# A change to a kernel

A Trainium2 kernel in raw Bass. Each change is traced through the code before it is run; then its result is given, and at the end why.

## The inputs

From the reference program:

~~~python
D_MODEL = 2048
BATCH = 1
SEQ = 256
DEPTH = 1
CHUNK = 64
QBLOCK = 128
EPS = 1e-6
MLA_HEADS = 8
MLA_NOPE = 128
MLA_ROPE = 64
MLA_V = 128
MLA_QK = MLA_NOPE + MLA_ROPE
Q_LORA = 512
KV_LORA = 256
ROPE_THETA = 10000.0
DSA_HEADS = 8
DSA_HD = 128
IDX_HEADS = 16
IDX_HD = 64
DSA_TOPK = 256
REL_BUCKETS = 32
REL_MAX_DIST = 128
PEER_HEADS = 8
PEER_NKEYS = 128
PEER_EXPERTS = PEER_NKEYS * PEER_NKEYS
PEER_DKEY = 256
PEER_TOPK = 16
MIX_WIDTH = MLA_HEADS * MLA_V + DSA_HEADS * DSA_HD
IN_SPLITS = (Q_LORA, KV_LORA, MLA_ROPE,
             DSA_HEADS * DSA_HD, DSA_HEADS * DSA_HD, DSA_HEADS * DSA_HD,
             IDX_HEADS * IDX_HD, IDX_HD, IDX_HEADS)
IN_WIDTH = sum(IN_SPLITS)
IN_OFFSETS = tuple(int(o) for o in np.cumsum(IN_SPLITS)[:-1])
kernel_name = "hybrid_mla_dsa_peer_block"
_drawn_inputs = setup_inputs
def setup_inputs(seed: int = 0) -> dict:
    key = jax.random.key(seed)
    ks = jax.random.split(key, 20)
    f32 = jnp.float32
    def nrm(k, shape, scale):
        return jax.random.normal(k, shape, f32) * scale
    def gain(k, shape):
        return 1.0 + 0.01 * jax.random.normal(k, shape, f32)
    return {
        "x": nrm(ks[0], (BATCH, SEQ, D_MODEL), 1.0),
        "g_attn": gain(ks[1], (DEPTH, D_MODEL)),
        "w_in": nrm(ks[2], (DEPTH, D_MODEL, IN_WIDTH), D_MODEL ** -0.5),
        "g_cq": gain(ks[3], (DEPTH, Q_LORA)),
        "g_ckv": gain(ks[4], (DEPTH, KV_LORA)),
        "w_uq": nrm(ks[5], (DEPTH, Q_LORA, MLA_HEADS * MLA_QK), Q_LORA ** -0.5),
        "w_ukv": nrm(ks[6], (DEPTH, KV_LORA, MLA_HEADS * (MLA_NOPE + MLA_V)), KV_LORA ** -0.5),
        "g_mla_q": gain(ks[7], (DEPTH, MLA_QK)),
        "g_mla_k": gain(ks[8], (DEPTH, MLA_QK)),
        "g_dsa_q": gain(ks[9], (DEPTH, DSA_HD)),
        "g_dsa_k": gain(ks[10], (DEPTH, DSA_HD)),
        "rel_bias": nrm(ks[11], (REL_BUCKETS, DSA_HEADS), 0.5),
        "w_o": nrm(ks[12], (DEPTH, MIX_WIDTH, D_MODEL), MIX_WIDTH ** -0.5),
        "g_ffn": gain(ks[13], (DEPTH, D_MODEL)),
        "w_pq": nrm(ks[14], (DEPTH, D_MODEL, PEER_HEADS * PEER_DKEY), D_MODEL ** -0.5),
        "sub_keys": nrm(ks[15], (DEPTH, PEER_HEADS, 2, PEER_NKEYS, PEER_DKEY // 2), (PEER_DKEY // 2) ** -0.5),
        "u_tab": nrm(ks[16], (DEPTH, PEER_EXPERTS, D_MODEL), D_MODEL ** -0.5),
        "v_tab": nrm(ks[17], (DEPTH, PEER_EXPERTS, D_MODEL), PEER_HEADS ** -0.5),
    }
def setup_inputs(seed=0):
    import zlib
    import numpy as np
    out = dict(_drawn_inputs(seed))
    spreads = {}
    factors = {'g_cq': 8.0,
     'g_ckv': 7.848,
     'g_mla_q': 8.0,
     'g_mla_k': 8.0,
     'g_dsa_q': 41.918,
     'g_dsa_k': 42.111,
     'g_ffn': 24.16,
     'rel_bias': 6.302}
    for name, (base, spread) in spreads.items():
        noise = np.random.default_rng([zlib.crc32(name.encode()), seed]).standard_normal(out[name].shape)
        drawn = base * np.exp(spread * noise) if base else spread * noise
        out[name] = __import__('jax').numpy.asarray(drawn.astype(out[name].dtype))
    for name, factor in factors.items():
        out[name] = (out[name] * factor).astype(out[name].dtype)
    return out
~~~

## The kernel

This version passes the check below. Parts that the changes do not touch are left out, as marked.

~~~python
import math
from contextlib import ExitStack
import concourse.bass as bass
import numpy as np
from concourse import mybir
def build_block(nc, io):
    F32 = mybir.dt.float32
    F32R = mybir.dt.float32r
    U32 = mybir.dt.uint32
    BF16 = mybir.dt.bfloat16
    ALU = mybir.AluOpType
    ACT = mybir.ActivationFunctionType
    AX = mybir.AxisListType.X
    ds = bass.ds
    P = 128
    SEQ, D = io["x"].shape
    TT = SEQ // P
    KD = D // P
    IN_W = io["w_in"].shape[1]
    QL, CKV, ROPE = 512, 256, 64
    NH, NOPE, HD = 8, 128, 128
# ... lines 22 to 24 left out
    TOPK, NKEY = 16, 128
# ... lines 26 to 35 left out
    UNIT = 1024
# ... lines 37 to 44 left out
    XW = D // NX
# ... lines 46 to 49 left out
    N_DN = SEQ - P
    NRING, NROW = 4, 6
    N_PICK = NH * TOPK
# ... lines 53 to 57 left out
    with ExitStack() as ctx:
        def sb(name, shape, dt=F32):
            return ctx.enter_context(nc.sbuf_tensor(name, shape, dt))
        def sem(name):
            return ctx.enter_context(nc.semaphore(name))
# ... lines 63 to 73 left out
        acts = sb("acts", [P, NKEY * SEQ])
# ... lines 75 to 79 left out
        ident = sb("ident", [P, P])
# ... lines 81 to 87 left out
        ps = ctx.enter_context(nc.psum_tensor("ps", [P, 8, 512], F32))
# ... lines 89 to 130 left out
        A_HF = NKEY * N_DN
        A_HS = A_HF + KD * N_DN
        A_ACC = A_HS + D
        A_ROW = A_ACC + D
        A_SCORE = A_ROW + 2 * D
        A_LIST = A_SCORE + TT * D
        A_TK = NKEY * SEQ - HOT
        assert A_LIST + 4 * NKEY <= A_TK
        hF = region(A_HF, KD * N_DN).rearrange("p (k t) -> p k t", k=KD)
        hs = region(A_HS, D)
        acc = region(A_ACC, D)
        row = [region(A_ROW + D * i, D) for i in range(2)] + [late[:, (2 + i) * D:(3 + i) * D] for i in range(4)]
        x2 = [acc, region(A_WU, D)]
# ... lines 144 to 147 left out
        subk = region(A_SUBK, 16 * NKEY).rearrange("p (c n) -> p c n", c=16)
        expert_no, used_sum = region(A_LIST, NKEY), region(A_LIST + NKEY, NKEY)
        unit_rows, value_rows = region(A_LIST + 2 * NKEY, NKEY).bitcast(U32), region(A_LIST + 3 * NKEY, N_PICK).bitcast(U32)
        ring = [raw_all[:, 2 * UNIT * i:2 * UNIT * i + 2 * UNIT] for i in range(2)] + [late[:, 2 * UNIT * i:2 * UNIT * i + 2 * UNIT] for i in range(2)]
        first_units = [region(2 * UNIT * i, 2 * UNIT) for i in range(2)]
        idx = sel[:, 0:N_PICK].bitcast(U32)
        w_sp = sel[:, N_PICK:2 * N_PICK]
        a_sel = sel[:, 2 * N_PICK:3 * N_PICK]
        assert A_TK + 1504 <= NKEY * SEQ
        A_ONES = FIRST_G * N_DN
# ... lines 158 to 163 left out
        pair16 = lambda at: region(A_TK + 1280 + at, 32).rearrange("p (f j) -> p f j", f=2)
# ... lines 165 to 167 left out
        hot0 = [at[:, 0:8 * P].rearrange("p (t f n) -> p t f n", t=4, f=2) for at in (hot_a, hot_b)]
        hot1 = [at[:, 8 * P:HOT].rearrange("p (t n) -> p t n", t=4) for at in (hot_a, hot_b)]
        gate_part = [gate_hi[:, :].bitcast(F32), slotT[:, 2, :]]
        assert A_TK <= NKEY * SEQ - HOT
        def gate_sums(par):
            return ps[:, 4 + 2 * par:6 + 2 * par, :].rearrange("p b (t f e) -> p (b t) f e", t=2, f=2)
        acts_c = [region(N_DN * c, N_DN) for c in range(NKEY)]
        acts_e = region(0, NKEY * N_DN).rearrange("p (e t) -> p e t", t=N_DN)
        x_rest, o_rest = region(0, D), region(D, D)
        outT = region(2 * D, KD * N_DN).rearrange("p (k t) -> p k t", k=KD)
# ... lines 178 to 187 left out
        raw_ready = [sem(f"raw_ready{i}") for i in range(NRAW)]
        hi_done, lo_done, piece_used = sem("hi_done"), sem("lo_done"), sem("piece_used")
        xT_in = [sem(f"xT_in{i}") for i in range(KD // 2)]
        x_in = [sem(f"x_in{i}") for i in range(NX)]
        const_in, gain_in, mask_in, wu_in = sem("const_in"), sem("gain_in"), sem("mask_in"), sem("wu_in")
        hot_in, vec_mm, vec_ready, vec_out, bias_in = sem("hot_in"), sem("vec_mm"), sem("vec_ready"), sem("vec_out"), sem("bias_in")
        x_back, subk_in, x2_done, x2_stored, x2_back = sem("x_back"), sem("subk_in"), sem("x2_done"), sem("x2_stored"), sem("x2_back")
        x_sq, x_sum, x_root, rs_ready, diag_done = sem("x_sq"), sem("x_sum"), sem("x_root"), sem("rs_ready"), sem("diag_done")
        xT_mm, hThi_done, hTlo_done = sem("xT_mm"), sem("hThi_done"), sem("hTlo_done")
        proj_done, c_root, cn_done = sem("proj_done"), sem("c_root"), sem("cn_done")
        side_mm, side_done = sem("side_mm"), sem("side_done")
        sq_done, ss_done, h_root, tok_ready, acc_done = sem("sq_done"), sem("ss_done"), sem("h_root"), sem("tok_ready"), sem("acc_done")
        first_hi, first_lo = sem("first_hi"), sem("first_lo")
        logit_mm, logit_done, exp_done, prob_done = sem("logit_mm"), sem("logit_done"), sem("exp_done"), sem("prob_done")
        pT_mm, pT_done, y_mm, yhi_done, ylo_done = sem("pT_mm"), sem("pT_done"), sem("y_mm"), sem("yhi_done"), sem("ylo_done")
        qr_done, score_mm, score_done = sem("qr_done"), sem("score_mm"), sem("score_done")
        head_step, slot_ready, cexp_done, slot_done = sem("head_step"), sem("slot_ready"), sem("cexp_done"), sem("slot_done")
        slotT_mm, slotT_done, ones_set, applied = sem("slotT_mm"), sem("slotT_done"), sem("ones_set"), sem("applied")
        gelu_done, hot_eq, hot_done, gate_mm, low_out, gated = sem("gelu_done"), sem("hot_eq"), sem("hot_done"), sem("gate_mm"), sem("low_out"), sem("gated")
        unit_in = [sem(f"unit_in{i}") for i in range(NRING)]
        first_in = [sem(f"first_in{i}") for i in range(2)]
        value_in = [sem(f"value_in{i}") for i in range(NRING)]
# ... lines 210 to 218 stand in the diff
        kv_h = [kv[b].rearrange("p (h d) -> p h d", h=NH) for b in range(TT)]
        qm_h = [qm[b].rearrange("p (h d) -> p h d", h=NH) for b in range(TT)]
        def head_blocks(src, off, g):
            return [src[:, off + 128 * (4 * g + i):off + 128 * (4 * g + i) + 128] for i in range(4)]
        def nope_blocks(src, g):
            return [src[:, 4 * g + i, 0:NOPE] for i in range(4)]
        W_IN_ORDER = [0, 1, 7, 8, 9, 2, 3, 4, 5, 6]
        SLOTS = 8 * (N_IN - 2) + 16
        LATENT_T = {2: (0, 1, 2, 3), 3: (4, 5)}
# ... lines 228 to 235 left out
        for b, slots in ((0, (18, 19, 20)), (1, (21, 24, 22))):
            t = slice(b * P, b * P + P)
# ... lines 238 to 242 left out
        for b, slot_no in ((0, 26), (1, 28)):
            t = slice(b * P, b * P + P)
# ... lines 245 to 247 left out
        for b in range(TT):
            t = slice(b * P, b * P + P)
# ... lines 250 to 265 left out
        N_EARLY = sum(g[0] < DOTS_AT for g in groups)
        SIDE_DOT = SIDE_T + N_EARLY
        SIDE_T2 = SIDE_DOT + DOTS
        SIDE_END = SIDE_T2 + len(groups) - N_EARLY
        def side_bank(x):
            return 4 + x % 4
        NT = 4
        def norm_bank(k):
            return 4 + k % NT
# ... lines 275 to 287 stand in the diff
            if g < 2:
# ... lines 289 to 296 stand in the diff
        @block.sync
        def _(sp):
            def load(u, j, src):
                if not (isinstance(u, int) and u < NRAW):
                    sp.wait_ge(lo_done, u * 2 - 2 * (NRAW - 1))
                dst = raw[j % NRAW][:, 0:src.free_size()]
                if len(src.shape) == 3:
                    dst = dst.rearrange("p (k n) -> p k n", k=src.shape[1])
                sp.dma_start(dst, src).then_inc(raw_ready[j % NRAW], 16)
            win = io["w_in"].rearrange("(k p) n -> p k n", p=P)
            for n in range(8):
                k = slice(2 * n, 2 * n + 2)
                if n:
                    sp.dma_start(xT[:, k, :], io["xT"][:, k, :]).then_inc(xT_in[n], 16)
                load(n, n, win[:, k, 0:512])
            sp.dma_start(ident[:, :], io["ident"]).then_inc(const_in, 16)
            sp.dma_start(eps[:, :], io["eps"]).then_inc(const_in, 16)
            for j in range(8):
                load(8 + j, j, win[:, 2 * j:2 * j + 2, 512:1024])
            with sp.Fori(7, N_IN - 1) as n:
                for j in range(8):
                    load(n * 8 + (j - 40), j, win[:, 2 * j:2 * j + 2, ds(n * 512, 512)])
            for j in range(8):
                load(32 + j, j, win[:, 2 * j:2 * j + 2, 512 * (N_IN - 1):IN_W])
            with sp.Fori(2, 7) as n:
                for j in range(8):
                    load(n * 8 + (24 + j), j, win[:, 2 * j:2 * j + 2, ds(n * 512, 512)])
            wo = io["w_o"].rearrange("(k p) n -> p k n", p=P)
            for group in range(2):
                with sp.Fori(0, D // 512) as n:
                    for j in range(4):
                        k = 8 * group + 2 * j
                        load(n * 4 + (B_WO + 16 * group + j), j, wo[:, k:k + 2, ds(n * 512, 512)])
            def u_unit(v):
                return io["u_tab"][ds(v * P, P), :]
            with sp.Fori(0, U_PQ // 8) as i:
                for j in range(4):
                    load(i * 4 + (B_PQ + j), j, io["w_pq"][ds(i * (4 * P) + j * P, P), :])
            sp.wait_ge(piece_used, 2 * B_PQ + 2)
            for j in range(2):
                sp.dma_start(first_units[j], u_unit(j)).then_inc(first_in[j], 16)
            with sp.Fori(U_PQ // 8, U_PQ // 4) as i:
                for j in range(4):
                    load(i * 4 + (B_PQ + j), j, io["w_pq"][ds(i * (4 * P) + j * P, P), :])
            for j in range(2):
                sp.wait_ge(lo_done, 2 * (B_U + 2 * j + 1) - 2 * (NRAW - 1))
                sp.dma_start(ring[j], u_unit(NRING + j)).then_inc(unit_in[j], 16)
            sp.wait_ge(piece_used, 2 * B_U)
            for j in range(2, NRING):
                sp.dma_start(ring[j], u_unit(j)).then_inc(unit_in[j], 16)
            sp.wait_ge(unit_used, 3)
            sp.dma_start(ring[2], u_unit(NRING + 2)).then_inc(unit_in[2], 16)
            with sp.Fori(2, NKEY // NRING) as i:
                for j in range(0, NRING, 2):
                    sp.wait_ge(unit_used, i * NRING + (j + 1 - NRING))
                    sp.dma_start(ring[j], u_unit(i * NRING + j)).then_inc(unit_in[j], 16)
            def v_unit(u):
                sp.wait_ge(unit_used, NKEY + u + 1 - NRING)
                sp.dma_start(ring[u % NRING], io["v_tab"][u * P:u * P + P, :]).then_inc(unit_in[u % NRING], 16)
            for u in (0, 2, *range(NRING, V_FULL)):
                v_unit(u)
            sp.wait_ge(x2_stored, 16)
            for n in range(4):
                sp.wait_ge(unit_used, NKEY + 24 + 16 * n)
                cols = slice(512 * n, 512 * n + 512)
                sp.dma_start(x_rest[:, cols], io["x2_scratch"][:, cols]).then_inc(x2_back, 16)
# ... lines 363 to 369 stand in the diff
            sp.wait_ge(x2_stored, 16)
            sp.wait_ge(vec_out, 16)
        @block.gpsimd
        def _(pool):
            pool.dma_start(acts[0:32, A_BIAS:A_BIAS + 512], io["bucket_hot"]).then_inc(hot_in, 16)
            pool.dma_start(acts[0:32, A_BIAS + 512:A_BIAS + 520], io["rel_bias"]).then_inc(hot_in, 16)
            pool.wait_ge(piece_used, 1)
            pool.dma_start(iota[:, :], io["iota"]).then_inc(mask_in, 16)
            pool.dma_start(early[:, 1280:1408], io["rope_tab"]).then_inc(mask_in, 16)
            pool.dma_start(early[:, 512:1024], io["chunk_mask"]).then_inc(mask_in, 16)
            pool.dma_start(early[:, 1408:1536], io["rope_gain"].to_broadcast([P, 128])).then_inc(mask_in, 16)
            x_cols, x_rows = acts[:, 0:TT * D].rearrange("p (b d) -> p b d", b=TT), io["x"].rearrange("(b p) d -> p b d", p=P)
            for n in range(NX):
                pool.wait_ge(piece_used, 2 * n + 2)
                cols = slice(n * XW, n * XW + XW)
                pool.dma_start(x_cols[:, :, cols], x_rows[:, :, cols]).then_inc(x_in[n], 16)
# ... lines 386 to 391 left out
            pool.dma_start(io["bias_scratch"], acts[0:8, A_VEC:A_VEC + 512].unsqueeze(1).to_broadcast([8, SKEW, 512])).then_inc(vec_out, 16)
            pool.wait_ge(vec_out, 16)
            for b in range(TT):
                for p in range(0, P, SKEW):
                    first = SEQ - 1 - b * P - p
                    src = bass.AP(io["bias_scratch"].tensor, first, [[511, SKEW], [512 * SKEW, NH], [1, SEQ]])
# ... lines 398 to 403 left out
            pool.dma_start(row[1], io["g_row"].to_broadcast([P, D])).then_inc(gain_row_in, 16)
# ... lines 405 to 407 left out
            def gather(r):
                kind, n = ROWS[r]
# ... lines 410 to 417 left out
                if r >= NROW:
                    pool.wait_ge(row_used, r + 1 - NROW)
                if kind == "u":
                    pool.indirect_dma_start(row[r % NROW], None, io["u_rows"], bass.IndirectOffsetOnAxis(ap=idx[:, n:n + 1], axis=0)).then_inc(row_in[r % NROW], 16)
                else:
                    pool.indirect_dma_start(row[r % NROW], None, io["v_tab"], bass.IndirectOffsetOnAxis(ap=value_rows[:, n:n + 1], axis=0),
                                            bounds_check=LAST_ROW, oob_is_err=False).then_inc(row_in[r % NROW], 16)
            def gathers(first, end):
                for r in range(first, end):
                    gather(r)
            gathers(0, NROW)
            pool.wait_ge(score_done, 2 * NH)
            pool.wait_ge(x2_stored, 16)
            pool.memset(region(A_ONES, NKEY * N_DN - A_ONES), 1.0).then_inc(ones_set, 1)
            gathers(NROW, ROWS_U)
            done = ROWS_U
            for u in range(V_FULL, NKEY):
                for k, (first, end) in enumerate(UNIT_GROUPS):
                    if u == first:
                        pool.wait_ge(unit_ready, k + 1)
                pool.wait_ge(unit_used, NKEY + u + 1 - NRING)
                pool.indirect_dma_start(ring[u % NRING], None, io["v_tab"], bass.IndirectOffsetOnAxis(ap=unit_rows[:, u:u + 1], axis=0),
                                        bounds_check=LAST_ROW, oob_is_err=False).then_inc(value_in[u % NRING], 16)
                end = ROWS_U + (len(ROWS) - ROWS_U) * (u + 1 - V_FULL) // (NKEY - V_FULL)
# ... lines 442 to 444 left out
        def _(act):
# ... lines 446 to 451 left out
            def split_hi(u, j, w=PIECE):
                act.wait_ge(raw_ready[j % NRAW], (u - j % NRAW) * (16 // NRAW) + 16)
                for half in range(2):
                    if not (isinstance(u, int) and 2 * u + half < NPART):
                        act.wait_ge(piece_used, u * 2 + (half + 1 - NPART))
                    nc.scalar.activation(whi[(2 * j + half) % NPART][:, 0:w], raw[j % NRAW][:, half * w:half * w + w], ACT.Copy).then_inc(hi_done, 1)
            def norm_square(nth, xs, junk_to, b, n):
# ... lines 459 to 462 left out
                cols = slice(n * XW, n * XW + XW)
                nc.scalar.activation(junk_to[b][:, cols], xs[b][:, cols], ACT.Square, accum_out=ss_part[:, b, n:n + 1]).then_inc(x_sq, 1)
# ... lines 465 to 491 left out
            def exps(j):
                S = P * (JOBS[j][2] + 1)
# ... lines 494 to 499 left out
            def probT_out(j):
                S = P * (JOBS[j][2] + 1)
# ... lines 502 to 504 left out
                nc.scalar.activation(probT[j % 2][:, 0:2 * S], ps[:, 6, 0:2 * S], ACT.Copy).then_inc(pT_done, 1)
            def y_out(j):
# ... lines 507 to 510 left out
                nc.scalar.activation(dst, ps[:, 7, 0:256].rearrange("p (h t) -> p h t", h=2), ACT.Copy).then_inc(yhi_done, 1)
# ... lines 512 to 530 left out
            for s in range(SLOTS):
                split_hi(16 + s, s, width(W_IN_ORDER[s // 8 + 2]) if s < 8 * (N_IN - 2) else PIECE)
                if s in FIRST_AT:
                    for k in range(2 * FIRST_AT.index(s), 2 * FIRST_AT.index(s) + 2):
                        act.wait_ge(piece_used, 16 * (N_IN - 1) + k + 1)
                        nc.scalar.activation(hT_hi[:, k, :], y_first[:, k, :], ACT.Copy).then_inc(first_hi, 1)
# ... lines 537 to 571 left out
                for c in range(2 * (s - 1 - DOTS_AT), 2 * (s - 1 - DOTS_AT) + 2):
                    if 0 <= c < DOTS:
                        S = P * (c // (IH // 2) + 1)
# ... lines 575 to 613 left out
            def queries_out(c):
                act.wait_ge(piece_used, 2 * (B_PQ + PQ_UNITS.index((c, 1))) + 2)
                nc.scalar.activation(qr[:, c, :], ps[:, c % 2, 0:SEQ], ACT.Copy).then_inc(qr_done, 1)
            def scores_out(hp):
                for b in range(TT):
                    g = TT * hp + b
                    act.wait_ge(score_mm, g + 1)
                    nc.scalar.activation(score[b][:, 2 * hp:2 * hp + 2, :], ps[:, 2 + g % 4, 0:2 * P].rearrange("p (c n) -> p c n", c=2),
                                         ACT.Copy, scale=rs_x[:, b:b + 1]).then_inc(score_done, 1)
# ... lines 623 to 632 left out
            scores_out(NH - 1)
            act.wait_ge(x2_stored, 16)
            def gelu(c):
# ... lines 636 to 641 left out
                nc.scalar.activation(dst, ps[:, c % 4, 0:N_DN], ACT.Gelu).then_inc(gelu_done, 1)
            def hot_scale(g):
                act.wait_ge(hot_eq, g + 1)
                hot = hot0[g % 2]
                for k in range(4):
                    t = 4 * g + k
                    nc.scalar.activation(hot[:, k, 0, :], hot[:, k, 1, :].bitcast(F32), ACT.Copy, scale=gate_part[0][:, t:t + 1]).then_inc(hot_done, 1)
                act.wait_ge(hot_done, 8 * g + 4)
                for k in range(4):
                    t = 4 * g + k
                    nc.scalar.activation(hot[:, k, 1, :], hot[:, k, 1, :].bitcast(F32), ACT.Copy, scale=gate_part[1][:, t:t + 1]).then_inc(hot_done, 1)
            def gate_low_out(g):
# ... lines 654 to 656 left out
                nc.scalar.activation(gate_low[:, :].rearrange("p (t e) -> p t e", t=4), gate_sums(g % 2)[:, :, 1, :], ACT.Copy).then_inc(low_out, 1)
            def row_gelu(h):
                act.wait_ge(row_used, U_LAST[h] + 1)
                cols = slice(TOPK * h, TOPK * h + TOPK)
                nc.scalar.activation(a_sel[:, cols], a_sel[:, cols], ACT.Gelu).then_inc(a_done, 1)
            scale_after = {group_chunk(g) - 1: g for g in range(N_GRP)}
            low_after = {group_chunk(g): g for g in range(N_GRP)}
            def odd_unit(c):
                act.wait_ge(unit_used, c + 1 - NRING)
                src = io["u_tab"] if c < NKEY else io["v_tab"]
                act.dma_start(ring[c % NRING], src[c % NKEY * P:c % NKEY * P + P, :]).then_inc(unit_in[c % NRING], 16)
            for c in range(NKEY):
# ... lines 669 to 671 left out
                if c == FIRST_G - 4:
                    act.wait_ge(slot_ready, TT * NH)
# ... lines 674 to 676 left out
                if c in scale_after:
                    hot_scale(scale_after[c])
                for h in range(NH):
                    if c == WEIGH_AT.get(h):
                        row_gelu(h)
            def units_used(first, end):
                for u in range(first, end):
                    if u >= V_FULL + 12:
# ... lines 685 to 690 stand in the diff
                units_used(first, end)
# ... lines 692 to 701 stand in the diff
            V = nc.vector
            def link(*ins):
                for i in ins:
                    i.then_inc(dve_chain, 1)
                links[0] += len(ins)
                dve.wait_ge(dve_chain, links[0])
            def split_lo(u, j, w=PIECE):
                for half in range(2):
# ... lines 710 to 715 left out
            def norm_sum(nth):
                dve.wait_ge(x_sq, 2 * NX * (nth + 1))
                V.tensor_reduce(ss_x, ss_part, AX, ALU.add).then_inc(x_sum, 1)
# ... lines 719 to 721 left out
            def norm_lo(nth, gain, k):
                dve.wait_ge(hThi_done, nth * KD + k + 1)
                V.scalar_tensor_tensor(hT_lo[:, k, :], norm_chunk(nth, k), gains[:, gain + k:gain + k + 1],
                                       hT_hi[:, k, :].bitcast(F32), ALU.mult, ALU.subtract).then_inc(hTlo_done, 1)
# ... lines 726 to 729 left out
            for u in range(16):
                split_lo(u, u)
                for k in range(2 * u + 2, min(2 * u + 4, KD)):
                    norm_lo(0, G_ATTN, k)
                if u == 9:
                    dve.wait_ge(vec_mm, 1)
                    V.tensor_copy(acts[0:8, A_VEC:A_VEC + 512], ps[0:8, 7, :]).then_inc(vec_ready, 1)
# ... lines 737 to 740 left out
            def per_head(b, kind, n):
                return rs_h[:, b, kind, :].unsqueeze(2).to_broadcast([P, NH, n])
            tmp = [rope_tmp[i].rearrange("p (h c) -> p h c", h=NH) for i in range(4)]
            half = ROPE // 2
            TURNS = ((0, 0), (1, 1), (0, 1), (1, 0))
            def rope_products(b):
                q = qm_h[b][:, :, NOPE:QK]
                k = proj[b][:, O_KR:O_KR + ROPE]
                link(V.tensor_tensor(q, q, rope_gain[:, 0, :].unsqueeze(1).to_broadcast([P, NH, ROPE]), ALU.mult),
                     V.tensor_tensor(k, k, rope_gain[:, 1, :], ALU.mult))
                link(*[V.tensor_tensor(tmp[i], q[:, :, part * half:part * half + half],
                                       rope_tab[:, f, b, :].unsqueeze(1).to_broadcast([P, NH, half]), ALU.mult) for i, (part, f) in enumerate(TURNS)])
            def rotated_queries(b):
                qp = qpad.rearrange("p (a r d) -> p a r d", r=2, d=128)
                ops = []
                for r in range(2):
                    t4 = [t.rearrange("p (a r) c -> p a r c", r=2)[:, :, r, :] for t in tmp]
                    ops.append(V.tensor_tensor(qp[:, :, r, r * ROPE:r * ROPE + half], t4[0], t4[1], ALU.subtract))
                    ops.append(V.tensor_tensor(qp[:, :, r, r * ROPE + half:r * ROPE + ROPE], t4[2], t4[3], ALU.add))
                link(*ops)
            def rotated_keys(b):
                k, kt, rot = proj[b][:, O_KR:O_KR + ROPE], rope_tmp[0], rope_tmp[4]
                link(*[V.tensor_tensor(kt[:, i * half:i * half + half], k[:, part * half:part * half + half], rope_tab[:, f, b, :], ALU.mult)
                       for i, (part, f) in enumerate(TURNS)])
                link(V.tensor_tensor(rot[:, 0:half], kt[:, 0:half], kt[:, half:2 * half], ALU.subtract),
                     V.tensor_tensor(rot[:, half:ROPE], kt[:, 2 * half:3 * half], kt[:, 3 * half:4 * half], ALU.add))
                V.tensor_tensor(krot.rearrange("p (h d) -> p h d", h=NH), rot.unsqueeze(1).to_broadcast([P, NH, ROPE]), per_head(b, 1, ROPE), ALU.mult).then_inc(tok_ready, 1)
            def score_keys(c):
                b, pr = c // (IH // 2), c % (IH // 2)
                S = P * (b + 1)
                acc = work[b][:, 0:S]
                dve.wait_ge(side_done, SIDE_DOT + c + 1)
                for r in range(2):
# ... lines 774 to 776 left out
                    if h:
                        ins = V.scalar_tensor_tensor(acc, dot, w, acc, ALU.mult, ALU.add)
                    else:
                        ins = V.tensor_scalar(acc, dot, w, None, ALU.mult)
# ... lines 781 to 790 left out
            def logits(j):
                g, pr, b = JOBS[j]
                S = P * (b + 1)
# ... lines 794 to 797 left out
                for hh in range(2):
                    h = 2 * pr + hh
                    add = bias[b][:, h, 0:S] if g else chunk_mask[:, b, 0:S]
# ... lines 801 to 804 left out
            def normalise(j):
                S = P * (JOBS[j][2] + 1)
# ... lines 807 to 818 left out
            def residual(i):
# ... lines 820 to 825 left out
                for b in range(TT):
                    cols = x2[b][:, n * 512:n * 512 + 512]
                    V.tensor_tensor(cols, ps[:, 2 * (i % 2) + b, :], cols, ALU.add).then_inc(x2_done, 1)
            for s in range(SLOTS):
# ... lines 830 to 834 left out
                if s == 2:
                    dve.wait_ge(c_root, 2)
                    link(V.reciprocal(rs_c, rs_c))
                    for b in range(TT):
                        V.tensor_scalar(proj[b][:, O_CQ:O_CQ + QL], proj[b][:, O_CQ:O_CQ + QL], rs_c[:, b:b + 1], None, ALU.mult).then_inc(cn_done, 1)
                        V.tensor_scalar(proj[b][:, O_CKV:O_CKV + CKV], proj[b][:, O_CKV:O_CKV + CKV], rs_c[:, 2 + b:3 + b], None, ALU.mult).then_inc(cn_done, 1)
                if s == 4:
                    dve.wait_ge(mask_in, 64)
                for b in range(TT):
                    if s == ROOT_AT[b]:
                        dve.wait_ge(sq_done, 16 * (b + 1))
                        V.tensor_scalar(ss_h[:, b, 1, :], ss_h[:, b, 1, :], ss_kr[:, b:b + 1], None, ALU.add).then_inc(ss_done, 1)
                    if s == ROOT_AT[b] + 1:
# ... lines 848 to 851 left out
                        V.tensor_tensor(kn, kn, per_head(b, 1, NOPE), ALU.mult).then_inc(tok_ready, 1)
# ... lines 853 to 880 left out
                if 0 <= turn - 4 * TT < TT:
                    b = turn - 4 * TT
                    S = P * (b + 1)
# ... lines 884 to 891 left out
                if s in (ROOT2_AT, ROOT2_AT + 1):
                    b = s - ROOT2_AT
                    kd = proj[b][:, O_KD:O_VD].rearrange("p (h d) -> p h d", h=NH)
                    V.tensor_tensor(kd, kd, per_head(b, 3, HD), ALU.mult).then_inc(tok_ready, 1)
                for j, at in enumerate(JOB_AT):
                    if s == at + 1:
                        logits(j)
                for j, at in enumerate(JOB_AT):
                    if s == at + 2:
                        normalise(j)
                for j, at in enumerate(JOB_AT):
                    if s == at + 4 and JOBS[j][0]:
# ... lines 904 to 927 left out
            V.tensor_scalar(diag, ident[:, :], rs_x[:, 1:2], None, ALU.mult).then_inc(diag_done, 1)
            for k in range(0, KD, 4):
                V.tensor_tensor(hF[:, k:k + 4, :], hT_hi[:, k:k + 4, P:SEQ].bitcast(F32), hT_lo[:, k:k + 4, P:SEQ].bitcast(F32),
                                ALU.add).then_inc(hF_raw, 1)
# ... lines 932 to 936 left out
            for k in range(0, KD, 4):
                V.tensor_tensor(hF[:, k:k + 4, :], hF[:, k:k + 4, :], rs_row.unsqueeze(1).to_broadcast([P, 4, N_DN]), ALU.mult).then_inc(hF_done, 1)
# ... lines 939 to 943 left out
            def top_k(b, hp, between=lambda: None):
                i = NH * b + hp
# ... lines 946 to 959 left out
                step(V.tensor_copy(top_i, top_iu),
                     V.tensor_tensor(cand.rearrange("p (i j) -> p i j", i=TOPK), top_v[:, 0, :].unsqueeze(2).to_broadcast([P, TOPK, TOPK]),
                                     top_v[:, 1, :].unsqueeze(1).to_broadcast([P, TOPK, TOPK]), ALU.add))
# ... lines 963 to 975 left out
                between()
                step(V.tensor_tensor(pick, c_digit.unsqueeze(3).to_broadcast([P, 2, TOPK, TOPK]),
                                     iota[:, 0:TOPK].unsqueeze(1).unsqueeze(1).to_broadcast([P, 2, TOPK, TOPK]), ALU.is_equal))
                between()
                step(V.tensor_tensor(pick, pick, top_i.unsqueeze(2).to_broadcast([P, 2, TOPK, TOPK]), ALU.mult))
                between()
                for f in range(2):
                    V.tensor_reduce(slot[:, f, to:to + TOPK], pick[:, f], AX, ALU.add)
# ... lines 984 to 999 stand in the diff
                cols = slice(TOPK * h, TOPK * h + TOPK)
                link(V.tensor_tensor(w_sp[:, cols], a_sel[:, cols], w_sp[:, cols], ALU.mult))
                link(V.tensor_scalar(a_sel[:, cols], w_sp[:, cols], 0.0, SKIP, ALU.is_equal, ALU.mult))
                V.tensor_tensor(value_rows[:, cols], a_sel[:, cols], idx[:, cols], ALU.add).then_inc(value_ready, 1)
            def list_units(k):
                first, end = UNIT_GROUPS[k]
                dve.wait_ge(expert_in, 16)
                dve.wait_ge(used_done, end - V_FULL)
                link(V.tensor_scalar(used_sum[:, first:end], used_sum[:, first:end], 0.0, SKIP, ALU.is_equal, ALU.mult))
                V.tensor_tensor(unit_rows[:, first:end], used_sum[:, first:end], expert_no[:, first:end], ALU.add).then_inc(unit_ready, 1)
# ... lines 1010 to 1014 left out
            def row_numbers(h):
                cols = slice(TOPK * h, TOPK * h + TOPK)
                V.scalar_tensor_tensor(idx[:, cols], slot[:, 0, cols], float(NKEY), slot[:, 1, cols], ALU.mult, ALU.add).then_inc(idx_ready, 1)
# ... lines 1018 to 1025 left out
            V.scalar_tensor_tensor(hs, x2[0], rs_x[:, 0:1], row[1], ALU.mult, ALU.mult).then_inc(hs_ready, 1)
            dve.wait_ge(hs_ready, 1)
            for hp in range(N_AHEAD, NH):
                top_k(0, hp)
                row_numbers(hp)
                next_row(2)
            for hp in range(NH):
                top_k(1, hp)
                next_row(2)
            next_row(2)
# ... lines 1036 to 1043 left out
            def gate(g):
                if g == 0:
                    dve.wait_ge(ones_set, 1)
                    dve.wait_ge(gelu_done, FIRST_G)
# ... lines 1048 to 1053 left out
                link(V.tensor_tensor(low, low, gate_sums(g % 2)[:, :, 0, :], ALU.add))
                V.tensor_tensor(a, a, low, ALU.mult).then_inc(gated, 1)
                gates_made[0] += 1
            def apply(c):
                dve.wait_ge(gelu_done, c + 1)
# ... lines 1059 to 1062 left out
                V.tensor_tensor(acts_c[c], acts_c[c], gelu_buf[c % 2], ALU.mult).then_inc(applied, 1)
# ... lines 1064 to 1066 left out
            link(V.tensor_reduce(gate_sum[:, 0, :], gates, AX, ALU.add))
            link(V.reciprocal(gate_sum[:, 1, :], gate_sum[:, 0, :]))
            V.tensor_tensor(gates, gates, gate_sum[:, 1, :].unsqueeze(2).to_broadcast([P, TT * NH, TOPK]), ALU.mult).then_inc(slot_done, 1)
            dve.wait_ge(slot_done, 1)
            V.tensor_copy(w_sp, slot[:, 2, 0:N_PICK]).then_inc(gsp_ready, 1)
            next_row(2)
# ... lines 1073 to 1081 left out
            next_row()
# ... lines 1083 to 1085 left out
            next_row()
            gate(1)
            g = 2
            for c in range(FIRST_G + 4, NKEY):
# ... lines 1090 to 1094 left out
                    g += 1
                apply(c - 1)
                if c % 8 in (1, 4, 6):
                    next_row()
                if c == 102:
                    weigh(0)
                    weigh(1)
            assert g == N_GRP
            apply(NKEY - 1)
# ... lines 1104 to 1122 stand in the diff
            def norm_transpose(k):
                if k >= NT:
                    pe.wait_ge(hTlo_done, KD + k + 1 - NT)
                for b in range(TT):
                    ins = nc.tensor.transpose(ps[:, norm_bank(k), b * P:b * P + P], x2[b][:, k * P:k * P + P], ident[:, :])
                ins.then_inc(xT_mm, 1)
            def norm_transposes(group):
                pe.wait_ge(x2_done, 2 * (NX + group + 1))
                for k in range(4 * group, 4 * group + 4):
                    norm_transpose(k)
            def tall_unit(u, j, k0, par, w, start, stop):
                for kk in range(2):
# ... lines 1135 to 1137 left out
                    t = [slice(b * P, b * P + P) for b in range(TT)]
                    for b in range(TT):
                        mm(out[b], hT_hi[:, k, t[b]], whi[part][:, 0:w], start=start and kk == 0, stop=False)
                    for b in range(TT):
                        mm(out[b], hT_lo[:, k, t[b]], whi[part][:, 0:w], start=False, stop=False)
                    pe.wait_ge(lo_done, u * 2 + (kk + 1))
                    for b in range(TT):
                        ins = mm(out[b], hT_hi[:, k, t[b]], wlo[part][:, 0:w], start=False, stop=stop and kk == 1)
# ... lines 1146 to 1150 left out
            def up_projection(g):
# ... lines 1152 to 1158 left out
                for k in range(ks):
                    ins = mm(ps[:, bank, :], src[:, k, b * P:b * P + P], w[:, k, :], start=k == 0, stop=k == ks - 1)
                ins.then_inc(side_mm, 1)
            def indexer_dots(c):
                b, pr = c // (IH // 2), c % (IH // 2)
                S = P * (b + 1)
# ... lines 1165 to 1167 left out
                for r in range(2):
                    ins = mm(ps[:, bank, r * S:r * S + S], qiT[:, pr, b * P:b * P + P], kiT[:, r, 0:S], start=True, stop=True)
                ins.then_inc(side_mm, 1)
            def products(j):
                g, pr, b = JOBS[j]
                S = P * (b + 1)
                t = slice(b * P, b * P + P)
# ... lines 1175 to 1178 left out
                for hh in range(2):
                    h = 2 * pr + hh
                    out = ps[:, 4 + j % 2, hh * S:hh * S + S]
                    if g == 0:
                        mm(out, qTn[:, h, t], kTn[:, h, 0:S], start=True, stop=False)
                        ins = mm(out, qTr[:, h, t], kTr[:, pr, 0:S], start=False, stop=True)
                    else:
                        ins = mm(out, qdT[:, h, t], kdT[:, h, 0:S], start=True, stop=True)
                ins.then_inc(logit_mm, 1)
            def prob_transpose(j):
# ... lines 1189 to 1191 left out
                for i in range(2 * (JOBS[j][2] + 1)):
                    ins = nc.tensor.transpose(ps[:, 6, i * P:i * P + P], logit[j % 2][:, i * P:i * P + P], ident[:, :])
# ... lines 1194 to 1217 left out
            mm(ps[0:8, 7, :], acts[0:32, A_BIAS + 512:A_BIAS + 520], acts[0:32, A_BIAS:A_BIAS + 512], start=True, stop=True).then_inc(vec_mm, 1)
# ... lines 1219 to 1276 left out
            def wide_piece(pair, r, half):
# ... lines 1278 to 1281 left out
                for kk in range(4):
                    k = 8 * part + 4 * half + kk
                    w = slice(kk * P, kk * P + P)
                    mm(out, whi[piece % NPART][:, w], hT_hi[:, k, :], start=k == 0, stop=False)
                    mm(out, whi[piece % NPART][:, w], hT_lo[:, k, :], start=False, stop=False)
                pe.wait_ge(lo_done, 2 * B_PQ + piece + 1)
                for kk in range(4):
                    k = 8 * part + 4 * half + kk
                    ins = mm(out, wlo[piece % NPART][:, kk * P:kk * P + P], hT_hi[:, k, :], start=False, stop=k == KD - 1)
                ins.then_inc(piece_used, 1)
            def spread_rs():
                pe.wait_ge(diag_done, 1)
                mm(ps[:, 6, 0:P], ones, diag, start=True, stop=True).then_inc(rs_mm, 1)
            def head_scores(hp):
                pe.wait_ge(qr_done, 2 * hp + 2)
                for b in range(TT):
# ... lines 1298 to 1300 left out
                    for i in range(2):
                        c = 2 * hp + i
                        ins = mm(ps[:, 2 + g % 4, i * P:i * P + P], qr[:, c, b * P:b * P + P], subk[:, c, :], start=True, stop=True)
                    ins.then_inc(score_mm, 1)
            pe.wait_ge(x2_done, 2 * (2 * NX - 1))
            for pair in range(NH):
                for r in range(4):
                    if pair and r < 2:
                        pe.wait_ge(qr_done, 2 * pair + r - 1)
                    for half in range(2):
                        if not pair:
                            pe.wait_ge(hTlo_done, KD + 8 * (r // 2) + 4 * half + 4)
# ... lines 1313 to 1320 left out
            head_scores(NH - 1)
            pe.wait_ge(hF_done, 4)
            def u_chunk(i, q):
                if not (isinstance(i, int) and i == 0):
                    pe.wait_ge(gelu_done, i * 4 + (q - 3))
                elif q == 2:
                    pe.wait_ge(score_done, 2 * NH)
# ... lines 1328 to 1332 left out
                unit = first_units[q] if early_unit else ring[q]
                for k in range(KD):
                    ins = mm(ps[:, q, 0:N_DN], unit[:, k * P:k * P + P], hF[:, k, :], start=k == 0, stop=k == KD - 1)
                ins.then_inc(unit_used, 1)
            def slot_transposes():
                pe.wait_ge(slot_done, 1)
                for f in range(3):
                    ins = nc.tensor.transpose(ps[:, 7, f * P:f * P + P], slot[:, f, P:SEQ], ident[:, :])
                ins.then_inc(slotT_mm, 1)
            def gate_group(g, par, first):
                if not first:
                    pe.wait_ge(gated, g - 1)
                pe.wait_ge(hot_done, g * 8 + 8)
                for k in range(4):
                    at = 2 * P * (k % 2)
                    ins = mm(ps[:, 4 + 2 * par + k // 2, at:at + 2 * P], hot1[par][:, k, :], hot0[par][:, k].rearrange("p f n -> p (f n)"), start=True, stop=True)
# ... lines 1349 to 1355 left out
            slot_transposes()
            for q in range(4):
                u_chunk(FG, q)
                if q >= 2:
                    gate_group(q - 2, q - 2, True)
            with pe.Fori(FG + 1, NKEY // 4) as i:
                for q in range(4):
                    u_chunk(i, q)
# ... lines 1364 to 1373 stand in the diff
                    pe.wait_ge(unit_in[q], i * 16 + (16 * NKEY // NRING + (16 if q >= 2 else 0)))
# ... lines 1375 to 1389 stand in the diff
            pe.wait_ge(applied, NKEY - FIRST_G)
            for q in range(1, 4):
                v_chunk(0, q)
            for i in range(1, V_FULL // NRING):
                for q in range(4):
                    v_chunk(i, q)
            with pe.Fori(V_FULL // NRING, NKEY // 4 - 1) as i:
                for q in range(4):
# ... lines 1398 to 1405 stand in the diff
    nf = np.maximum(n, 1).astype(np.float32)
    large = 8 + (np.log(nf / np.float32(8)) / np.float32(math.log(16)) * np.float32(8)).astype(np.int32)
    return np.where(rel > 0, 16, 0) + np.where(n < 8, n, np.minimum(large, 15))
def shape_constants(seq):
    half, chunk, tiles = 32, 64, seq // 128
    pos = np.arange(seq)
    freqs = np.float32(10000.0) ** (np.float32(-2.0) * np.arange(half, dtype=np.float32) / np.float32(2 * half))
    ang = pos.astype(np.float32)[:, None] * freqs[None, :]
    rope = np.stack([np.cos(ang), np.sin(ang)]).reshape(2, tiles, 128, half).transpose(2, 0, 1, 3).reshape(128, -1)
# ... lines 1415 to 1418 left out
    made = {
        "ident": np.eye(128), "iota": np.tile(np.arange(128), (128, 1)), "eps": np.full((128, 1), 1e-6),
# ... lines 1421 to 1453 left out
~~~

## The check

Each version is built for the chip and then run in the instruction-level simulator with its race detector on. The run must end, and the outputs must be finite and agree with the reference within bounds. A version can fail by a data race, a semaphore race, a deadlock, NaN or inf, wrong values, a read of memory that it has not written, or a refusal by the build. The simulator fills memory that was never written with NaN and refuses most reads of bytes that still belong to an earlier tile. The race detector takes semaphore waits and drains, with what follows from them, as order. Queue order serves between TensorE's matmuls and transposes, except in the row-tile case below; on another engine it does not order a compute instruction's write after an earlier compute instruction's read, whatever the distance. It also counts as data races, when nothing orders them, two engines on one PSUM bank and 32-partition quadrant, reads included; two matmuls from different row tiles of one tiling mode into one bank and quadrant; and two Pool instructions in which different Q7 cores both read or both write the same 16 partitions, the cores being counted from each operand's start partition. A wait on an engine's compute instruction covers its earlier compute instructions. Most reads of SBUF or PSUM bytes last written under another tensor's name are refused, padding included.

## Change 1, to the kernel above

~~~diff
--- before.py
+++ after.py
@@ -210,9 +210,10 @@
         row_in = [sem(f"row_in{i}") for i in range(NROW)]
         unit_used, row_used = sem("unit_used"), sem("row_used")
         hF_done, rs_mm, rs_row_done, hF_raw, gain_row_in, hs_ready, idx_ready = sem("hF_done"), sem("rs_mm"), sem("rs_row_done"), sem("hF_raw"), sem("gain_row_in"), sem("hs_ready"), sem("idx_ready")
+        hs_moved = sem("hs_moved")
         warm_set, gsp_ready, a_done, value_ready = sem("warm_set"), sem("gsp_ready"), sem("a_done"), sem("value_ready")
         expert_in, used_done, unit_ready = sem("expert_in"), sem("used_done"), sem("unit_ready")
-        pair_mm, outT_done, outT_mm = sem("pair_mm"), sem("outT_done"), sem("outT_mm")
+        bank_mm, outT_done, outT_mm = sem("bank_mm"), sem("outT_done"), sem("outT_mm")
         out_ready, out_sent = sem("out_ready"), sem("out_sent")
         dve_chain, act_chain = sem("dve_chain"), sem("act_chain")
         JOBS = [(g, pr, b) for g in range(2) for pr in range(NH // 2) for b in range(TT)]
@@ -275,13 +276,14 @@
         def norm_chunk(nth, k):
             return ps[:, norm_bank(k), 0:SEQ] if nth else xT[:, k, :]
         N_AHEAD = 3
-        U_FIRST = 48
+        U_FIRST = N_PICK
         ROWS = [("u", n) for n in range(U_FIRST)]
         for n in range(U_FIRST, N_PICK):
             ROWS += [("u", n), ("v", n - U_FIRST)]
         ROWS += [("v", n) for n in range(N_PICK - U_FIRST, N_PICK)]
         U_LAST = [ROWS.index(("u", TOPK * h + TOPK - 1)) for h in range(NH)]
         ROWS_U = 58
+        V_ROW = [ROWS.index(("v", n)) for n in (0, N_PICK - 1)]
         WEIGH_AT = {0: 100, 1: 100, 2: 125}
         UNIT_GROUPS = [(V_FULL, 24), (24, 64), (64, NKEY)]
         def group_chunk(g):
@@ -289,8 +291,9 @@
                 return FIRST_G + 2 + g
             return FIRST_G + 2 * g
         PQ_UNITS = [(2 * (u // 4) + u % 2, u // 2 % 2) for u in range(U_PQ)]
-        def pair_bank(p):
-            return (p + 4) % 8
+        def out_bank(b):
+            return ps[:, 4 + b, :]
+        held = ps[:, 0:4, :].rearrange("p b n -> p (b n)")
         block = ctx.enter_context(nc.Block())
         def width(n):
             return LAST_W if isinstance(n, int) and n == N_IN - 1 else 512
@@ -363,7 +366,7 @@
             sp.wait_ge(row_used, 2 * N_PICK)
             sp.dma_start(io["out"][0:P, :], acc).then_inc(out_sent, 16)
             for n in range(4):
-                sp.wait_ge(out_ready, 2 * n + 2)
+                sp.wait_ge(out_ready, n + 1)
                 cols = slice(n * 512, n * 512 + 512)
                 sp.dma_start(io["out"][P:SEQ, cols], o_rest[:, cols]).then_inc(out_sent, 16)
             sp.wait_ge(out_sent, 16 * 5)
@@ -685,6 +688,9 @@
                         act.wait_ge(used_done, u - V_FULL - 11)
                     at = P * (u % 12)
                     nc.scalar.activation(early[:, at:at + P], acts_c[u], ACT.Abs, accum_out=used_sum[:, u:u + 1]).then_inc(used_done, 1)
+            act.wait_ge(gelu_done, NKEY)
+            for n in range(4):
+                nc.scalar.activation(ps[:, n, :], hs[:, 512 * n:512 * n + 512], ACT.Copy).then_inc(hs_moved, 1)
             act.wait_ge(applied, NKEY - FIRST_G)
             act.wait_ge(gated, N_GRP)
             for first, end in UNIT_GROUPS:
@@ -692,10 +698,9 @@
             for h in range(NH):
                 if h not in WEIGH_AT:
                     row_gelu(h)
-            for p in range(KD // 2):
-                act.wait_ge(pair_mm, p + 1)
-                nc.scalar.activation(outT[:, 2 * p:2 * p + 2, :], ps[:, pair_bank(p), 0:2 * N_DN].rearrange("p (k t) -> p k t", k=2),
-                                     ACT.Copy).then_inc(outT_done, 1)
+            for b in range(KD // 4):
+                act.wait_ge(bank_mm, b + 1)
+                nc.scalar.activation(outT[:, 4 * b:4 * b + 4, :], out_bank(b).rearrange("p (k t) -> p k t", k=4), ACT.Copy).then_inc(outT_done, 1)
         @block.vector
         def _(dve):
             links = [0]
@@ -984,16 +989,16 @@
                 V.tensor_scalar(slot[:, 2, to:to + TOPK], c_v, c_v[:, 0:1], None, ALU.subtract).then_inc(slot_ready, 1)
                 dve.wait_ge(slot_ready, i + 1)
             rows_done = [0]
-            def next_row(count=1):
+            def next_row(count=1, moved=False):
                 for r in range(rows_done[0], rows_done[0] + count):
                     kind, n = ROWS[r]
                     dve.wait_ge(row_in[r % NROW], 16 * (r // NROW + 1))
                     if kind == "u":
-                        V.scalar_tensor_tensor(row[r % NROW], row[r % NROW], 1.0, hs, ALU.mult, ALU.mult,
+                        V.scalar_tensor_tensor(row[r % NROW], row[r % NROW], 1.0, held if moved else hs, ALU.mult, ALU.mult,
                                                accum_out=a_sel[:, n:n + 1]).then_inc(row_used, 1)
                     else:
                         dve.wait_ge(row_used, r)
-                        V.scalar_tensor_tensor(acc, row[r % NROW], w_sp[:, n:n + 1], acc, ALU.mult, ALU.add).then_inc(row_used, 1)
+                        V.scalar_tensor_tensor(acc if r == V_ROW[1] else held, row[r % NROW], w_sp[:, n:n + 1], acc if r == V_ROW[0] else held, ALU.mult, ALU.add).then_inc(row_used, 1)
                     rows_done[0] += 1
             def weigh(h):
                 dve.wait_ge(a_done, h + 1)
@@ -1104,19 +1109,20 @@
             next_row(3)
             list_units(0)
             weigh(2)
-            next_row(8)
+            dve.wait_ge(hs_moved, 4)
+            next_row(8, True)
             list_units(1)
-            next_row(14)
+            next_row(14, True)
             list_units(2)
             for h in range(3, NH):
-                next_row(U_LAST[h] + 13 - rows_done[0])
+                next_row(U_LAST[h] + 1 - rows_done[0] + (5 if h < NH - 1 else 0), True)
                 weigh(h)
             next_row(len(ROWS) - rows_done[0])
             dve.wait_ge(x2_back, 64)
-            for p in range(KD // 2):
-                dve.wait_ge(outT_mm, p + 1)
-                cols = slice(256 * p, 256 * p + 256)
-                V.tensor_tensor(o_rest[:, cols], ps[:, pair_bank(p), 0:256], x_rest[:, cols], ALU.add).then_inc(out_ready, 1)
+            for b in range(KD // 4):
+                dve.wait_ge(outT_mm, b + 1)
+                cols = slice(512 * b, 512 * b + 512)
+                V.tensor_tensor(o_rest[:, cols], out_bank(b), x_rest[:, cols], ALU.add).then_inc(out_ready, 1)
         @block.tensor
         def _(pe):
             mm = nc.tensor.matmul
@@ -1364,10 +1370,10 @@
                     if q % 2 == 0:
                         gate_group(i * 2 + (q // 2 - 2 * FG), q // 2, False)
             pe.wait_ge(gated, N_GRP)
-            def out_transposes(p):
-                pe.wait_ge(outT_done, p + 1)
-                for k in range(2):
-                    ins = nc.tensor.transpose(ps[:, pair_bank(p), P * k:P * k + P], outT[:, 2 * p + k, :], ident[:, :])
+            def out_transposes(b):
+                pe.wait_ge(outT_done, b + 1)
+                for k in range(4):
+                    ins = nc.tensor.transpose(out_bank(b)[:, P * k:P * k + P], outT[:, 4 * b + k, :], ident[:, :])
                 ins.then_inc(outT_mm, 1)
             def v_chunk(i, q, first=False, last=False):
                 if isinstance(i, int) and i < V_FULL // NRING:
@@ -1375,15 +1381,13 @@
                 else:
                     pe.wait_ge(value_in[q], i * 16 + (16 - 16 * (V_FULL // NRING)))
                 for k in range(KD):
-                    if first and k == 8:
-                        pe.wait_ge(gelu_done, NKEY)
-                    at = N_DN * (k % 2)
-                    ins = mm(ps[:, pair_bank(k // 2), at:at + N_DN], ring[q][:, k * P:k * P + P], acts[:, ds(i * (4 * N_DN) + q * N_DN, N_DN)],
-                             start=first and k % 2 == 0, stop=last and k % 2 == 1)
-                    if last and k % 2:
-                        ins.then_inc(pair_mm, 1)
-                        if k >= 5:
-                            out_transposes(k // 2 - 2)
+                    at = N_DN * (k % 4)
+                    ins = mm(out_bank(k // 4)[:, at:at + N_DN], ring[q][:, k * P:k * P + P], acts[:, ds(i * (4 * N_DN) + q * N_DN, N_DN)],
+                             start=first and k % 4 == 0, stop=last and k % 4 == 3)
+                    if last and k % 4 == 3:
+                        ins.then_inc(bank_mm, 1)
+                    if last and k in (7, 11, 15):
+                        out_transposes(k // 4 - 1)
                 if not last:
                     ins.then_inc(unit_used, 1)
             v_chunk(0, 0, first=True)
@@ -1398,8 +1402,7 @@
                     v_chunk(i, q)
             for q in range(4):
                 v_chunk(NKEY // 4 - 1, q, last=q == 3)
-            for p in range(KD // 2 - 2, KD // 2):
-                out_transposes(p)
+            out_transposes(KD // 4 - 1)
     return nc
 def t5_bucket_of_distance(rel):
     n = np.abs(rel)
~~~

### Trace

1. Hunks in order.
- Adds semaphore `hs_moved`; renames `pair_mm` to `bank_mm`.
- `U_FIRST` goes from 48 to `N_PICK` = 128; adds `V_ROW`.
- `pair_bank` becomes `out_bank(b)` = bank 4+b; `held` is banks 0-3 as [128, 2048].
- SP: the `out_ready` wait becomes n+1.
- ACT: four copies of `hs` into banks 0-3 after `gelu_done >= NKEY`.
- ACT: `outT` copies, four of 512 columns.
- DVE `next_row`: u rows read `held` when `moved`; v rows accumulate in `held`, from `acc` and back to `acc`.
- DVE tail: wait `hs_moved >= 4`, new row counts, four adds of 512.
- PE: `out_transposes` four per bank; `v_chunk` packs four k per bank and loses the `gelu_done` wait; the tail is one `out_transposes(3)`.

2. Row list. `ROWS` is u0..u127 then v0..v127; the middle loop is empty. `U_LAST[h]` = 16h+15, `V_ROW` = [128, 255]. The length stays 256, matching `sp.wait_ge(row_used, 2 * N_PICK)`. Old `U_LAST`: 15, 31, 47, then 78 for h=3. `ROWS_U` = 58: `gathers(NROW, ROWS_U)` now covers only u rows; before, rows 49, 51 and so on were v rows waiting for `value_ready`. The waits in `gather` (410-417) are left out.

3. DVE counts. Is the first tail count negative? Old: `next_row(78 + 13 - rows_done)`. New for h=3: 63+1+5 = 69 minus `rows_done`. Rows before the tail, from printed calls: 5×2 = 10, 8×2 = 16, +2, +2, +1, +1 = 32; the c loop at three rows per 8 chunks depends on `FIRST_G`, which is left out; then +3+8+14 = 25. If `rows_done` exceeds 69, `range` is empty and `weigh(3)` follows with row 63 already done, so nothing breaks. h=4: 85, h=5: 101, h=6: 117, h=7: 127+1+0 = 128. Each `moved=True` call thus ends at or before row 128, and the last `next_row` without `moved` holds only v rows, provided `rows_done` after `next_row(14, True)` is at most 128; 57 plus at most 48 is 105.

4. Deadlock between Pool and DVE? Pool interleaves unit gathers (waits `unit_ready`, `unit_used`) with row gathers, `end = 58 + 198*(u+1-V_FULL)//(128-V_FULL)`, unchanged. `unit_ready` k+1 comes from `list_units(k)` at unchanged row counts, and up to there rows no longer need `value_ready`. V row 128 needs `value_ready` of `weigh(0)`, long done. v112 (row 240) needs `weigh(7)`, after row 127; Pool gathers in order and rows up to 127 precede it. `weigh(h)` waits `a_done >= h+1`; `row_gelu(h)` waits `row_used >= 16h+16`, met by the preceding `next_row`. ACT reaches `row_gelu(3)` after `units_used`, which needs `applied` and `gated`, both signalled before the DVE tail. No cycle there.

5. `hs_moved` cycle? ACT copies after `gelu_done >= 128`, its own count, and DVE waits after `apply(NKEY - 1)` and `list_units(0)`. `list_units(0)` waits `used_done`, produced after the copies on ACT, which depend on nothing from DVE's tail. The wait is for 4 of 4 increments from one engine, and is clean.

6. Banks 0-3 before the copies. `u_chunk` writes `ps[:, q, 0:N_DN]`; `gelu(c)` reads bank c%4. The wait `gelu_done >= NKEY` covers every gelu, whose inputs were the last u matmuls (its waits at 636-641 are left out, unchanged). So PE writes and ACT reads of banks 0-3 are over. PE no longer touches banks 0-3: `out_bank(k // 4)` is 4..7. `hs` was written by DVE under `hs_ready`; ACT has passed `row_gelu` waits on `row_used`, later DVE instructions, which cover it. The copies fill all 2048 fp32 columns, so `held` has no unwritten bytes, and fp32 is a legal write dtype.

7. Removed wait `gelu_done >= NKEY` at k=8 guarded banks 0-3 only (`pair_bank(4)` = 0). Bank 4-7 writes follow `pe.wait_ge(gated, N_GRP)`, the end of the `gate_sums` reads. Old code wrote banks 4-7 at k=0..7 under that wait, and the same banks now take k=0..15; `gate` reads `low` from `gate_low_out`, so ACT's reads precede `gated`.

8. Written-bits. First chunk: k=0 starts bank 4, columns 0-127; k=1,2,3 have `start=False` on columns 128-511, whose bits k=0 just cleared, so they overwrite. The Trainium skill's "PSUM — Partial Sum Buffer" gives this idiom: one start per bank, disjoint columns. Later chunks accumulate. Banks 5-7 follow with k=4, 8, 12.

9. Last chunk. `bank_mm` increments at k=3, 7, 11, 15. At k=7 `out_transposes(0)` waits `outT_done >= 1`: ACT copied bank 4 after `bank_mm >= 1`. k=11 gives b=1, k=15 gives b=2, the tail gives b=3. Transposes write bank 4+b only after ACT read it; DVE reads after `outT_mm >= b+1`. At k=7 `ins.then_inc(bank_mm)` comes before the call, and `not last` skips `unit_used`. `out_ready` reaches 4; SP waits n+1 for columns 512n. Shapes [P,4,128] and [P,512] agree. ACT reading bank 4 while PE writes bank 5 is a different bank.

10. Operand legality. A u row has one PSUM tensor input; its output is SBUF. A middle v row has `held` as the single PSUM input and as output, with `w_sp` a pointer scalar in SBUF. The PSUM page allows one PSUM tensor input on VectorE. The operand spans four banks; the Trainium skill's "Advanced Engine Details and Errata" states that trn2 reads several banks in one instruction. For a four-bank write the Trainium skill does not say; `gate_sums` views span two banks, so the flat view is formed as it is there. This remains a small build risk.

11. Overwriting `held` at row 128: it writes over `hs` while u rows read it? `dve.wait_ge(row_used, r)` with r=128 waits for all 128 u rows, so the write follows those reads. Rows 129..255 each wait `row_used >= r`, ordering read after write. Row 128 reads `acc` (the residual `x2[0]`) and row 255 writes `acc`; SP stores after `row_used >= 256`. The sum is acc + Σ w·row as before. The accumulation into `acc` in the old code began from the same initial value.

12. Engines sharing banks 0-3 during the tail: ACT's later work (`units_used`, `row_gelu`) is SBUF, the `outT` copies read 4-7, PE uses 4-7. DVE's first `held` read follows `hs_moved >= 4`. `next_row(3)` before that wait reads SBUF `hs`, while ACT also reads it, which is harmless in SBUF. Lines 1104-1108 are partly unseen but precede the wait and use `hs`.

13. `x_rest` and `outT` overlay `acts` 0..8192 under unchanged waits: the `outT` copy b=0 now writes k=0..3 (offset 4096-4607) after `bank_mm >= 1`, while the last chunk reads `acts_c[127]` at 16256; earlier chunks are covered by that wait.

14. Weighing. No certain fault was found. The riskiest new access is row 128's write into `held` over the copied `hs`, closed by `dve.wait_ge(row_used, r)`; next is the ACT copy into banks 0-3, closed by `act.wait_ge(gelu_done, NKEY)`. Remaining doubts are a four-bank PSUM write at build, and the unseen `gather` waits. The version is expected to pass.

Verdict before the run: it passes the check (chance of passing: 80 in 100).

### Result

The version passed the check.

## Why change 1 passed

A near version failed with a data race:

~~~text
PsumBankConflict: PSUM bank conflict (core 0): PE WRITE(ps) and the earlier Activation READ(ps) both use PSUM bank 4, partitions 0-31, and nothing orders them: the earlier instruction is Activation instruction #1218 and engine PE is only synchronized with Activation instructions through #1217.
Prior Instruction I-4693 : ACT Activation wait:S[pair_mm]>=1 out=[dt.float32@acts_set+4352:[[32768, 128], [1, 256]]] in=[dt.float32@ps_set+2304:[[4096, 128], [1, 256]], 0, 1, 0] func=ActivationFunctionType.Copy  update:S[outT_done]++1
[cut]
~~~

From that version to this one (the hunks that bear on the fault; 4 others are left out):

~~~diff
--- before.py
+++ after.py
@@ -292,6 +292,6 @@
             return FIRST_G + 2 * g
         PQ_UNITS = [(2 * (u // 4) + u % 2, u // 2 % 2) for u in range(U_PQ)]
-        def pair_out(p):
-            return ps[:, 4 + p // 2, 256 * (p % 2):256 * (p % 2) + 256]
+        def out_bank(b):
+            return ps[:, 4 + b, :]
         held = ps[:, 0:4, :].rearrange("p b n -> p (b n)")
         block = ctx.enter_context(nc.Block())
@@ -699,8 +699,7 @@
                 if h not in WEIGH_AT:
                     row_gelu(h)
-            for p in range(KD // 2):
-                act.wait_ge(pair_mm, p // 2 + 1)
-                nc.scalar.activation(outT[:, 2 * p:2 * p + 2, :], pair_out(p).rearrange("p (k t) -> p k t", k=2),
-                                     ACT.Copy).then_inc(outT_done, 1)
+            for b in range(KD // 4):
+                act.wait_ge(bank_mm, b + 1)
+                nc.scalar.activation(outT[:, 4 * b:4 * b + 4, :], out_bank(b).rearrange("p (k t) -> p k t", k=4), ACT.Copy).then_inc(outT_done, 1)
         @block.vector
         def _(dve):
@@ -1372,8 +1371,8 @@
                         gate_group(i * 2 + (q // 2 - 2 * FG), q // 2, False)
             pe.wait_ge(gated, N_GRP)
-            def out_transposes(p):
-                pe.wait_ge(outT_done, p + 1)
-                for k in range(2):
-                    ins = nc.tensor.transpose(pair_out(p)[:, P * k:P * k + P], outT[:, 2 * p + k, :], ident[:, :])
+            def out_transposes(b):
+                pe.wait_ge(outT_done, b + 1)
+                for k in range(4):
+                    ins = nc.tensor.transpose(out_bank(b)[:, P * k:P * k + P], outT[:, 4 * b + k, :], ident[:, :])
                 ins.then_inc(outT_mm, 1)
             def v_chunk(i, q, first=False, last=False):
@@ -1383,11 +1382,11 @@
                     pe.wait_ge(value_in[q], i * 16 + (16 - 16 * (V_FULL // NRING)))
                 for k in range(KD):
-                    at = N_DN * (k % 2)
-                    ins = mm(pair_out(k // 2)[:, at:at + N_DN], ring[q][:, k * P:k * P + P], acts[:, ds(i * (4 * N_DN) + q * N_DN, N_DN)],
+                    at = N_DN * (k % 4)
+                    ins = mm(out_bank(k // 4)[:, at:at + N_DN], ring[q][:, k * P:k * P + P], acts[:, ds(i * (4 * N_DN) + q * N_DN, N_DN)],
                              start=first and k % 4 == 0, stop=last and k % 4 == 3)
                     if last and k % 4 == 3:
-                        ins.then_inc(pair_mm, 1)
-                    if last and k % 2 and k >= 5:
-                        out_transposes(k // 2 - 2)
+                        ins.then_inc(bank_mm, 1)
+                    if last and k in (7, 11, 15):
+                        out_transposes(k // 4 - 1)
                 if not last:
                     ins.then_inc(unit_used, 1)
~~~

The delicate place is the last `v_chunk`. There banks 4-7 pass from PE's matmuls to ACT's copy, back to PE's transposes, and then to DVE's add. The deciding rule is on the Trainium skill's "PSUM — Partial Sum Buffer" page, and the message applies it: two engines on one bank and quadrant must be ordered, even on disjoint columns.

Here each hand-over covers a whole bank. ACT reads `out_bank(b)` in one copy, and `pe.wait_ge(outT_done, b + 1)` in `out_transposes(b)` waits for that copy before any transpose writes the bank. DVE reads only after `dve.wait_ge(outT_mm, b + 1)`.

The near version split each bank into two halves with `pair_out(p)`. `out_transposes(0)` waited for `outT_done >= 1`, the copy of columns 0-255 only, and then wrote bank 4. The message names the second copy, I-4693. Its input offset 2304 is 4×512+256, the upper half of bank 4. Its output offset 4352 is 4096+256, which is `outT` at k=2. PE was synchronized through #1217, one short of #1218. The PE write is cut from the message, but only `out_transposes(0)` writes bank 4 after waiting for the first copy alone; `out_transposes(1)` waits for `outT_done >= 2`.

The original kernel used the same `p + 1` wait safely, because `pair_bank(p)` gave each pair its own bank. On a chip the near version would risk `PSUM_COLLISION` and wrong reads (not run).

The trace in hindsight. The forecast was right. Step 9 decided it by showing that transposes write bank 4+b only after `outT_done >= b+1`. Two details are false, and neither bears on the verdict. Step 13 puts the overlay at `acts` 0..8192, but `outT` ends at 4096 + 16×128 = 6144. Step 12 calls lines 1104-1108 partly unseen, but they stand whole in the diff, and the `next_row(8)` among them now follows the `hs_moved` wait and reads `held`. Step 14 ranked the `held` accesses as riskiest, but the near version broke at the bank 4-7 hand-over of step 9. Steps 2, 3, 4, 6 and 7 rested on left-out lines: the waits in `gather`, `gelu` and `gate`, and the value of `FIRST_G`. The pass settles two doubts for the build and the simulator: the four-bank VectorE write into `held`, and the unseen `gather` waits. The four-bank write on a chip is not run.

To carry over. When a change packs several matmul outputs into one PSUM bank, check that each wait handing the bank to another engine covers every access the previous engine makes to that bank and quadrant, not only to the same columns.
